# A change to a kernel

A Trainium2 kernel in Tile. Each change is traced through the code before it is run; then its result is given, and at the end why.

## The inputs

From the reference program:

~~~python
D_MODEL = 1024
BATCH = 1
SEQ = 256
DEPTH = 2
MEM_LEN = 256
CONV_WIDTH = 256
CONV_K = 3
RET_HEADS = 4
RET_QK_DIM = 64
RET_V_DIM = 128
RET_CHUNK = 128
RET_QK = RET_HEADS * RET_QK_DIM
RET_V = RET_HEADS * RET_V_DIM
ROPE_BASE = 10000.0
SG_GROUPS = 4
SG_GROUP_DIM = 64
SG_WIDTH = SG_GROUPS * SG_GROUP_DIM
SG_CHUNK = 128
N_BRANCH = 3
XA_HEADS = 4
XA_HEAD_DIM = D_MODEL // XA_HEADS
D_FF = -(-8 * D_MODEL // (3 * 256)) * 256
EPS = 1e-6
IN_WIDTHS = (CONV_WIDTH, CONV_WIDTH, CONV_WIDTH,
             RET_QK, RET_QK, RET_V, RET_V,
             2 * SG_WIDTH,
             N_BRANCH * D_MODEL)
IN_COLS = int(sum(IN_WIDTHS))
IN_SPLITS = [int(s) for s in np.cumsum(IN_WIDTHS)[:-1]]
kernel_name = "hybrid_conv_retention_sgu_xattn_block"
_drawn_inputs = setup_inputs
def setup_inputs(seed: int = 0) -> dict:
    key = jax.random.key(seed)
    ks = jax.random.split(key, 32)
    L = DEPTH
    f32 = jnp.float32
    def w(k, shape, fan_in):
        return jax.random.normal(k, shape, f32) * (fan_in ** -0.5)
    def gain(k, shape):
        return 1.0 + 0.02 * jax.random.normal(k, shape, f32)
    return {
        "x": jax.random.normal(ks[0], (BATCH, SEQ, D_MODEL), f32),
        "mem": jax.random.normal(ks[1], (BATCH, MEM_LEN, D_MODEL), f32),
        "norm_mix": gain(ks[2], (L, D_MODEL)),
        "w_in": w(ks[3], (L, D_MODEL, IN_COLS), D_MODEL),
        "conv_w": 0.5 * jax.random.normal(ks[4], (L, CONV_K, CONV_WIDTH), f32),
        "w_a_out": w(ks[5], (L, CONV_WIDTH, D_MODEL), CONV_WIDTH),
        "ret_gn": gain(ks[6], (L, RET_V)),
        "w_b_out": w(ks[7], (L, RET_V, D_MODEL), RET_V),
        "sg_ln": gain(ks[8], (L, SG_WIDTH)),
        "sg_w": w(ks[9], (L, SG_GROUPS, SG_CHUNK, SG_CHUNK), SG_CHUNK),
        "sg_b": 1.0 + 0.1 * jax.random.normal(ks[10], (L, SG_GROUPS, SG_CHUNK), f32),
        "w_c_out": w(ks[11], (L, SG_WIDTH, D_MODEL), SG_WIDTH),
        "w_o": w(ks[12], (L, D_MODEL, D_MODEL), D_MODEL),
        "norm_xa": gain(ks[13], (L, D_MODEL)),
        "norm_mem": gain(ks[14], (L, D_MODEL)),
        "xa_q": w(ks[15], (L, D_MODEL, D_MODEL), D_MODEL),
        "xa_k": w(ks[16], (L, D_MODEL, D_MODEL), D_MODEL),
        "xa_v": w(ks[17], (L, D_MODEL, D_MODEL), D_MODEL),
        "xa_o": w(ks[18], (L, D_MODEL, D_MODEL), D_MODEL),
        "norm_ffn": gain(ks[19], (L, D_MODEL)),
        "w1": w(ks[20], (L, D_MODEL, D_FF), D_MODEL),
        "w3": w(ks[21], (L, D_MODEL, D_FF), D_MODEL),
        "w2": w(ks[22], (L, D_FF, D_MODEL), D_FF),
        "final_norm": gain(ks[23], (D_MODEL,)),
    }
def setup_inputs(seed=0):
    import zlib
    import numpy as np
    out = dict(_drawn_inputs(seed))
    spreads = {}
    factors = {'ret_gn': 6.311,
     'sg_ln': 8.0,
     'norm_xa': 8.0,
     'norm_mem': 8.0,
     'norm_ffn': 3.065,
     'final_norm': 2.906}
    for name, (base, spread) in spreads.items():
        noise = np.random.default_rng([zlib.crc32(name.encode()), seed]).standard_normal(out[name].shape)
        drawn = base * np.exp(spread * noise) if base else spread * noise
        out[name] = __import__('jax').numpy.asarray(drawn.astype(out[name].dtype))
    for name, factor in factors.items():
        out[name] = (out[name] * factor).astype(out[name].dtype)
    return out
~~~

## The kernel

This version passes the check below.

~~~python
import math
from contextlib import ExitStack
import numpy as np
import concourse.bass as bass
import concourse.tile as tile
from concourse import mybir
from concourse.masks import make_identity
from concourse._compat import with_exitstack
F32 = mybir.dt.float32
F32R = mybir.dt.float32r
AF = mybir.ActivationFunctionType
ALU = mybir.AluOpType
AX = mybir.AxisListType
P = 128
D = 1024
S = 256
L = 2
KT = D // P
FF = 2816
FT = FF // P
EPS = 1e-6
TW = 1024
LAYER_COLS = 163840
NPAR = 48
WARM = 9
AHEAD = 1
IN = dict(ax=0, ac=256, ab=512, q=768, k=1024, v=1280, g=1792, z=2304, gates=2816)
class InOrder:
    def __init__(self, tc, engine):
        self.tc, self.engine, self.last = tc, engine, None
    def __getattr__(self, name):
        def issue(*args, **kwargs):
            ins = getattr(self.engine, name)(*args, **kwargs)
            ins = getattr(ins, "ins", ins)
            if self.last is not None:
                self.tc.add_manual_dep(
                    ins, self.last, mybir.DependencyInfo(mybir.DependencyClass.NoSync, mybir.DependencyReason.DATA),
                    reason="issue order")
            self.last = ins.name
            return ins
        return issue
@with_exitstack
def decoder_trunk(ctx: ExitStack, tc: tile.TileContext, a, out):
    nc = tc.nc
    V, A, G, T = nc.vector, nc.scalar, nc.gpsimd, InOrder(tc, nc.tensor)
    const = ctx.enter_context(tc.tile_pool(name="const", bufs=1))
    res = ctx.enter_context(tc.tile_pool(name="res", bufs=1))
    wts = ctx.enter_context(tc.tile_pool(name="wts", bufs=3))
    wrk = ctx.enter_context(tc.tile_pool(name="wrk", bufs=2))
    psm = ctx.enter_context(tc.tile_pool(name="psm", bufs=2, space=bass.MemoryType.PSUM))
    pss = ctx.enter_context(tc.tile_pool(name="pss", bufs=4, space=bass.MemoryType.PSUM))
    def tt(e, o, x, y, op):
        e.tensor_tensor(o, x, y, op=op)
    def f32(t):
        return t.bitcast(F32)
    def mid(t, n):
        return t.unsqueeze(1).broadcast_to([t.shape[0], n, t.shape[1]])
    ws = a["ws"]
    tiles = ws.shape[0]
    state = dict(pos=0, loaded=0)
    ready = []
    later = []
    def fetch():
        n = state["loaded"]
        if n == tiles:
            return
        state["loaded"] = n + 1
        raw = wts.tile([P, TW], F32, tag="raw", name=f"raw{n}", bufs=5)
        hi = wts.tile([P, TW], F32R, tag="hi", name=f"hi{n}", bufs=4)
        lo = wts.tile([P, TW], F32R, tag="lo", name=f"lo{n}", bufs=4)
        w = TW if n else TW // 2
        for c in range(0, TW, w):
            sl = slice(c, c + w)
            nc.sync.dma_start(raw[:, sl], ws[n, :, sl])
            A.activation(hi[:, sl], raw[:, sl], AF.Copy)
            tt(V, lo[:, sl], raw[:, sl], f32(hi[:, sl]), ALU.subtract)
        if n >= 4 and later:
            later.pop(0)()
        ready.append((hi, lo))
    def weights(cols):
        pos = state["pos"]
        while state["loaded"] <= min(pos // TW + AHEAD, tiles - 1):
            fetch()
        o = pos % TW
        state["pos"] = pos + cols
        hi, lo = ready[pos // TW]
        return hi[:, o:o + cols], lo[:, o:o + cols]
    def chunk_T(xs, kt, name, hooks=None, ps=None, ks=None):
        if ps is None:
            ps = psm.tile([P, 2, 2, S], F32, tag="mm", name=name)
        for k in ks or range(kt):
            if hooks and k in hooks:
                hooks[k]()
            wh, wl = weights(2 * P)
            x = xs(k)
            for i in range(2):
                c = slice(i * P, (i + 1) * P)
                T.matmul(ps[:, i].rearrange("p t s -> p (t s)"), wh[:, c], x.rearrange("p t s -> p (t s)"),
                         start=(k == 0), stop=False, skip_group_check=True)
                T.matmul(ps[:, i, 1], wl[:, c], x[:, 0], start=False, stop=(k == kt - 1), skip_group_check=True)
        return ps
    def chunk_N(xs, name, hooks=None, n=512):
        ps = psm.tile([P, 2, 512], F32, tag="mm", name=name)
        for k in range(KT):
            if hooks and k in hooks:
                hooks[k]()
            wh, wl = weights(n)
            x = xs(k)
            for b in range(2):
                sl = slice(b * P, (b + 1) * P)
                T.matmul(ps[:, b, 0:n], x[:, 1, sl], wh, start=(k == 0), stop=False)
                T.matmul(ps[:, b, 0:n], x[:, 0, sl], wh, start=False, stop=False)
                T.matmul(ps[:, b, 0:n], x[:, 0, sl], wl, start=False, stop=(k == KT - 1))
        return ps[:, :, 0:n]
    def chunk_y(xs, kt, name, n=2):
        ps = pss.tile([P, 2, S], F32, tag="sm", name=name)
        for k in range(kt):
            wh, wl = weights(n * P)
            x = xs(k)
            for i in range(n):
                c = slice(i * P, (i + 1) * P)
                T.matmul(ps[:, i], wh[:, c], x[:, 0], start=(k == 0 and i == 0), stop=False, skip_group_check=True)
                T.matmul(ps[:, i], wh[:, c], x[:, 1], start=False, stop=False, skip_group_check=True)
                T.matmul(ps[:, i], wl[:, c], x[:, 0], start=False, stop=(k == kt - 1 and i == n - 1),
                         skip_group_check=True)
        return ps
    def of(t, k0=0):
        return lambda k: t[:, k0 + k]
    def summed(ps):
        t = wrk.tile([P, 2, S], F32, tag="ev", name="ev", bufs=4)
        A.activation(t, ps[:, :, 1], AF.Copy)
        tt(V, t, ps[:, :, 0], t, ALU.add)
        return t
    def split(hl, x, scale=None):
        hi, lo = (hl[:, 0], hl[:, 1]) if len(hl.shape) == 3 else (hl[:, :, 0], hl[:, :, 1])
        if scale is None:
            A.activation(hi, x, AF.Copy)
            tt(V, lo, x, f32(hi), ALU.subtract)
        else:
            A.activation(hi, x, AF.Copy, scale=scale)
            V.scalar_tensor_tensor(lo, x, scale, f32(hi), ALU.mult, ALU.subtract)
    xT = res.tile([P, KT, S], F32, name="xT")
    xs = res.tile([P, KT, 2, S], F32R, name="xs")
    par = const.tile([P, L, NPAR], F32, name="par")
    A.dma_start(par, a["par"])
    ones = const.tile([P, P], F32, name="ones")
    V.memset(ones, 1.0)
    eps = const.tile([P, 1], F32, name="eps")
    V.memset(eps, EPS)
    A.activation(eps, eps, AF.Copy)
    warm = pss.tile([P, 512], F32, tag="sm", name="warm")
    for i in range(WARM):
        T.matmul(warm[:, 0:P], ones, ones, start=(i == 0), stop=(i == WARM - 1))
    ident = const.tile([P, P], F32, name="ident")
    make_identity(nc, ident)
    cs = const.tile([P, 2, 2, 64], F32, name="cs")
    dec = const.tile([P, 4, S], F32, name="dec")
    tril = const.tile([P, P], F32, name="tril")
    sgg = const.tile([P, L, 256], F32, name="sgg")
    gfin = const.tile([P, KT], F32, name="gfin")
    for t, n in ((cs, "cs"), (dec, "dec"), (tril, "tril"), (gfin, "gfin")):
        later.append(lambda t=t, n=n: nc.sync.dma_start(t, a[n]))
    later.append(lambda: nc.sync.dma_start(sgg, a["sgg"].partition_broadcast(P)))
    def param(l, name):
        o, n = dict(g_mix=(0, 8), g_xa=(8, 8), g_mem=(16, 8), g_ffn=(24, 8), gn=(32, 4),
                    conv=(36, 6), sgb=(42, 4))[name]
        return par[:, l, o:o + n]
    def add_squares(acc, x, first):
        sq = wrk.tile([P, 2, S], F32, tag="sq", name="sq", bufs=2)
        tt(G, sq, x, x, ALU.mult)
        if first:
            tt(G, acc, sq[:, 0], sq[:, 1], ALU.add)
        else:
            for i in range(2):
                tt(G, acc, acc, sq[:, i], ALU.add)
    def rstd_cols(accs, name):
        ps = pss.tile([P, 2], F32, tag="sm", name=f"{name}_ps")
        for i, acc in enumerate(accs):
            for b in range(2):
                T.matmul(ps[:, b:b + 1], acc[:, b * P:(b + 1) * P], ones[:, 0:1],
                         start=(i == 0 and b == 0), stop=(i == len(accs) - 1 and b == 1), skip_group_check=True)
        rn = wrk.tile([P, 4], F32, tag="rn", name=name, bufs=3)
        r, v = rn[:, 0:2], rn[:, 2:4]
        V.tensor_scalar(v, ps, 1.0 / D, EPS, ALU.mult, ALU.add)
        A.activation(r, v, AF.Sqrt)
        V.reciprocal(r, r)
        tt(V, v, v, r, ALU.mult)
        V.scalar_tensor_tensor(v, v, -0.5, r, ALU.mult, ALU.mult)
        V.scalar_tensor_tensor(r, v, 1.5, r, ALU.add, ALU.mult)
        return r
    def rows(rn, name):
        ps = pss.tile([P, S], F32, tag="sm", name=name)
        for b in range(2):
            T.transpose(ps[:, b * P:(b + 1) * P], rn[:, b:b + 1].broadcast_to([P, P]), ident)
        return ps
    def rows_kept(rn, name, rb=None):
        if rb is None:
            rb = wrk.tile([P, S], F32, tag="rb", name=name, bufs=2)
        A.activation(rb, rows(rn, f"{name}_ps"), AF.Copy)
        return rb
    def prepare(j, acc, gain):
        for n in (2 * j, 2 * j + 1):
            split(xs[:, n], xT[:, n], gain[:, n:n + 1])
        add_squares(acc, xT[:, 2 * j:2 * j + 2], j == 0)
    def new_acc(name):
        return wrk.tile([P, S], F32, tag="acc", name=name, bufs=2)
    def residual(ps, j):
        x = xT[:, 2 * j:2 * j + 2]
        tt(V, x, ps[:, :, 1], x, ALU.add)
        tt(V, x, ps[:, :, 0], x, ALU.add)
    def transposes(src, f, name):
        ps = pss.tile([P, 2, S], F32, tag="sm", name=f"{name}{f}")
        for i in range(2):
            for b in range(2):
                T.transpose(ps[:, i, b * P:(b + 1) * P], src[:, b, (f + i) * P:(f + i + 1) * P], ident)
        return ps
    acc = new_acc("acc0")
    for j in range(4):
        nc.sync.dma_start(xT[:, 2 * j:2 * j + 2], a["xT"][:, 2 * j:2 * j + 2])
        prepare(j, acc, param(0, "g_mix"))
        fetch()
    rm = const.tile([P, S], F32, name="rm")
    for l in range(L):
        mb = wrk.tile([P, 11, 512], F32, tag="B", name=f"mixb{l}", bufs=1)
        mm_ = wrk.tile([P, 8, 512], F32, tag="M", name=f"mixm{l}", bufs=1)
        mo = wrk.tile([P, 8, 2, S], F32R, tag="op", name=f"mo{l}", bufs=2)
        def pair(x):
            return x.rearrange("p b (h d) -> p b h d", h=8)
        qk = chunk_N(of(xs), f"qk{l}")
        nrm = {}
        def mix_cols():
            nrm["rn"] = rstd_cols([acc], f"rn_mix{l}")
        def mix_rows():
            nrm["rb"] = rows_kept(nrm["rn"], f"rb_mix{l}")
        vv = chunk_N(of(xs), f"v{l}", {2: mix_cols, 6: mix_rows})
        rn, rb = nrm["rn"], nrm["rb"]
        r2 = wrk.tile([P, S], F32, tag="r2", name=f"r2{l}", bufs=1)
        tt(G, r2, rb, rb, ALU.mult)
        t, ra, rbb = pair(mb[:, 0:2]), pair(mb[:, 2:4]), pair(mb[:, 4:6])
        for b in range(2):
            A.activation(t[:, b].rearrange("p h d -> p (h d)"), qk[:, b], AF.Copy, scale=rn[:, b:b + 1])
            tt(G, ra[:, b], t[:, b], mid(cs[:, b, 0], 8), ALU.mult)
            tt(G, rbb[:, b, :, 0:32], t[:, b, :, 32:64], mid(cs[:, b, 1, 0:32], 8), ALU.mult)
            tt(G, rbb[:, b, :, 32:64], t[:, b, :, 0:32], mid(cs[:, b, 1, 32:64], 8), ALU.mult)
            tt(G, ra[:, b], ra[:, b], rbb[:, b], ALU.add)
        vs = mm_[:, 0:2]
        for b in range(2):
            A.activation(vs[:, b], vv[:, b], AF.Copy, scale=rn[:, b:b + 1])
        zz = chunk_N(of(xs), f"z{l}")
        zt = mb[:, 8:10]
        for b in range(2):
            A.activation(zt[:, b], zz[:, b], AF.Gelu_apprx_tanh, scale=rn[:, b:b + 1])
        qkT = mb[:, 6:8].rearrange("p i (f s) -> p i f s", f=2)
        for i in range(2):
            A.activation(qkT[:, i], transposes(ra.rearrange("p b h d -> p b (h d)"), 2 * i, f"qkT{l}"), AF.Copy)
        wm = wrk.tile([P, 4, P], F32, tag="wm", name="wm", bufs=1)
        nc.sync.dma_start(wm, a["wsT"][:, l])
        tt(G, wm, wm, mid(tril, 4), ALU.mult)
        st6 = wrk.tile([P, 2, 6], F32, tag="st6", name="st6")
        mv2 = wrk.tile([P, 2, 2], F32, tag="mv2", name="mv2")
        for b in range(2):
            V.bn_stats(st6[:, b], zt[:, b, 256:512])
            V.bn_aggr(mv2[:, b], st6[:, b])
        rs2 = wrk.tile([P, 2], F32, tag="rs2", name="rs2")
        A.activation(rs2, mv2[:, :, 1], AF.Sqrt, bias=eps)
        V.reciprocal(rs2, rs2)
        vn = mm_[:, 7].rearrange("p (b d) -> p b d", b=2)
        for b in range(2):
            V.tensor_scalar(vn[:, b], zt[:, b, 256:512], mv2[:, b, 0:1], rs2[:, b:b + 1], ALU.subtract, ALU.mult)
        tt(G, vn, vn, mid(sgg[:, l], 2), ALU.mult)
        gg = chunk_N(of(xs), f"g{l}")
        sg = mm_[:, 5:7]
        for b in range(2):
            A.activation(sg[:, b], gg[:, b], AF.Silu, scale=rn[:, b:b + 1])
        scT = mm_[:, 2:5].rearrange("p i s -> p (i s)").rearrange("p (h s) -> p h s", h=4)
        for h in range(4):
            ps = pss.tile([P, 512], F32, tag="sm", name=f"sc{l}_{h}")
            r = slice(64 * (h % 2), 64 * (h % 2) + 64)
            hp = h // 2
            T.matmul(ps[:, 0:256], qkT[r, 1, hp, 0:P], qkT[r, 0, hp, :], start=True, stop=True)
            T.matmul(ps[:, 256:384], qkT[r, 1, hp, P:S], qkT[r, 0, hp, P:S], start=True, stop=True)
            tt(V, scT[:, h, 0:256], ps[:, 0:256], dec[:, h], ALU.mult)
            tt(V, scT[:, h, 256:384], ps[:, 256:384], dec[:, h, 0:P], ALU.mult)
        tx = summed(chunk_T(of(xs), KT, f"ax{l}"))
        vm = pss.tile([P, 4, 2, 64], F32, tag="sm", name=f"vm{l}")
        for g in range(4):
            T.matmul(vm[:, g], wm[:, g], vn[:, :, g * 64:(g + 1) * 64], start=True, stop=True)
        su = mb[:, 10].rearrange("p (b d) -> p b d", b=2)
        for g in range(4):
            sl = slice(g * 64, (g + 1) * 64)
            V.scalar_tensor_tensor(su[:, :, sl], vm[:, g], param(l, "sgb")[:, g:g + 1], zt[:, :, sl], ALU.add, ALU.mult)
        zp = wrk.tile([P, 2, S + 2], F32, tag="zp", name="zp", bufs=1)
        G.memset(zp[:, :, 0:2], 0.0)
        tt(G, tx, tx, mid(r2, 2), ALU.mult)
        tc_ = summed(chunk_T(of(xs), KT, f"ac{l}"))
        tt(G, zp[:, :, 2:], tc_, tx, ALU.mult)
        yc = mb[:, 5].rearrange("p (i s) -> p i s", i=2)
        cw = param(l, "conv")
        for i in range(2):
            V.tensor_scalar_mul(yc[:, i], zp[:, i, 2:], cw[:, 4 + i:5 + i])
            V.scalar_tensor_tensor(yc[:, i], zp[:, i, 1:S + 1], cw[:, 2 + i:3 + i], yc[:, i], ALU.mult, ALU.add)
            V.scalar_tensor_tensor(yc[:, i], zp[:, i, 0:S], cw[:, i:i + 1], yc[:, i], ALU.mult, ALU.add)
        rr = mb[:, 0:2].rearrange("p b (h d) -> p b h d", h=4)
        st8 = wrk.tile([P, 8, 6], F32, tag="st8", name="st8")
        mv8 = wrk.tile([P, 8, 2], F32, tag="mv8", name="mv8")
        rs8 = wrk.tile([P, 8], F32, tag="rs8", name="rs8")
        os_ = []
        for b in range(2):
            ps = pss.tile([P, 512], F32, tag="sm", name=f"o{l}_{b}")
            os_.append(ps)
            for h in range(4):
                hs = slice(h * P, (h + 1) * P)
                T.matmul(ps[:, hs], scT[:, h, b * P:(b + 1) * P], vs[:, 0, hs], start=True, stop=(b == 0))
                if b:
                    T.matmul(ps[:, hs], scT[:, h, 256:384], vs[:, 1, hs], start=False, stop=True)
            for h in range(4):
                V.bn_stats(st8[:, 4 * b + h], ps[:, h * P:(h + 1) * P])
                V.bn_aggr(mv8[:, 4 * b + h], st8[:, 4 * b + h])
        A.activation(rs8, mv8[:, :, 1], AF.Sqrt, bias=eps)
        V.reciprocal(rs8, rs8)
        for b in range(2):
            for h in range(4):
                i = 4 * b + h
                V.tensor_scalar(rr[:, b, h], os_[b][:, h * P:(h + 1) * P], mv8[:, i, 0:1], rs8[:, i:i + 1],
                                ALU.subtract, ALU.mult)
            rv = rr[:, b].rearrange("p h d -> p (h d)")
            tt(G, rv, rv, sg[:, b], ALU.mult)
        tb = summed(chunk_T(of(xs), KT, f"ab{l}"))
        tt(G, tb, tb, mid(rb, 2), ALU.mult)
        tt(G, yc, yc, tb, ALU.mult)
        split(mo[:, 0:2], yc)
        split(mo[:, 6:8], transposes(su, 0, f"suT{l}"))
        gs = wrk.tile([P, 24, S], F32, tag="A", name=f"gs{l}", bufs=1)
        for c in range(12):
            t = summed(chunk_T(of(xs), KT, f"gt{l}_{c}"))
            tt(V, t, t, mid(rb, 2), ALU.mult)
            A.activation(gs[:, 2 * c:2 * c + 2], t, AF.Sigmoid)
            if c == 2 and l == 0:
                macc = new_acc("macc")
                for j in range(4):
                    m2 = wrk.tile([P, 2, S], F32, tag="pp", name="m2", bufs=2)
                    nc.sync.dma_start(m2, a["memT"][:, 2 * j:2 * j + 2])
                    add_squares(macc, m2, j == 0)
            if c == 5 and l == 0:
                rm_n = rstd_cols([macc], "rm_n")
            if c == 6:
                if l == 0:
                    rows_kept(rm_n, "rm", rm)
                mmt = wrk.tile([P, KT, 2, S], F32R, tag="M", name=f"mmt{l}", bufs=1)
            if 6 <= c < 10:
                j = c - 6
                m2 = wrk.tile([P, 2, S], F32, tag="pp", name="m2", bufs=2)
                nc.sync.dma_start(m2, a["memT"][:, 2 * j:2 * j + 2])
                tt(G, m2, m2, mid(rm, 2), ALU.mult)
                for n in range(2):
                    split(mmt[:, 2 * j + n], m2[:, n], param(l, "g_mem")[:, 2 * j + n:2 * j + n + 1])
            if c == 1:
                for i in range(2):
                    ps = transposes(rr.rearrange("p b h d -> p b (h d)"), 2 * i, f"rT{l}")
                    for j in range(2):
                        f = 2 * i + j
                        split(mo[:, 2 + f], ps[:, j], param(l, "gn")[:, f:f + 1])
        mg = wrk.tile([P, 8, 2, S], F32R, tag="op", name=f"mg{l}", bufs=2)
        for c in range(4):
            ev = []
            for br, (k0, kn) in enumerate(((0, 2), (2, 4), (6, 2))):
                ps = chunk_y(of(mo, k0), kn, f"y{l}_{c}_{br}")
                e = wrk.tile([P, 2, S], F32, tag="ev", name="ye", bufs=4)
                tt(V, e, ps, gs[:, 8 * br + 2 * c: 8 * br + 2 * c + 2], ALU.mult)
                ev.append(e)
            tt(G, ev[0], ev[0], ev[1], ALU.add)
            tt(V, ev[0], ev[0], ev[2], ALU.add)
            split(mg[:, 2 * c:2 * c + 2], ev[0])
        kv = wrk.tile([P, 8, 2, S], F32R, tag="A", name=f"kT{l}", bufs=1)
        def keys(j, hooks=None):
            split(kv[:, 2 * j:2 * j + 2], summed(chunk_T(of(mmt), KT, f"k{l}_{j}", hooks=hooks)))
        keys(0)
        acc = new_acc(f"acc_xa{l}")
        for j in range(4):
            residual(chunk_T(of(mg), KT, f"wo{l}_{j}"), j)
            prepare(j, acc, param(l, "g_xa"))
        rs = wrk.tile([P, 2, 2], F32, tag="rs", name=f"rs{l}", bufs=1)
        def xa_cols():
            rn = rstd_cols([acc], f"rn_xa{l}")
            V.tensor_scalar_mul(rs[:, 0], rn, 1.0 / 16.0)
            V.tensor_scalar_mul(rs[:, 1], rn, -1.0 / 16.0)
        for j in range(1, 4):
            keys(j, {2: xa_cols} if j == 3 else None)
        qx = wrk.tile([P, 8, 2, S], F32R, tag="op", name=f"qx{l}", bufs=2)
        pt = wrk.tile([P, 8, 2, S], F32R, tag="op", name=f"pt{l}", bufs=2)
        vt = wrk.tile([P, 2, 2, D], F32R, tag="B", name=f"vt{l}", bufs=1)
        pps = {}
        def scores(h):
            ps = pss.tile([P, 2, S], F32, tag="sm", name=f"s{l}_{h}")
            for b in range(2):
                sl = slice(b * P, (b + 1) * P)
                for d in range(2):
                    n = 2 * h + d
                    T.matmul(ps[:, b], qx[:, n, 0, sl], kv[:, n, 0], start=(d == 0), stop=False)
                    T.matmul(ps[:, b], qx[:, n, 1, sl], kv[:, n, 0], start=False, stop=False)
                    T.matmul(ps[:, b], qx[:, n, 0, sl], kv[:, n, 1], start=False, stop=(d == 1))
            mx = wrk.tile([P, 2], F32, tag="mx", name="mx", bufs=4)
            V.reduce_max(mx, ps, axis=AX.X)
            tt(V, mx, mx, rs[:, 1], ALU.mult)
            pp = wrk.tile([P, 2, S], F32, tag="pp", name="pp", bufs=2)
            sm = wrk.tile([P, 2], F32, tag="sm2", name="sm2", bufs=4)
            for b in range(2):
                A.activation(pp[:, b], ps[:, b], AF.Exp, bias=mx[:, b:b + 1], scale=rs[:, 0, b:b + 1],
                             accum_out=sm[:, b:b + 1])
            V.reciprocal(sm, sm)
            for b in range(2):
                V.tensor_scalar_mul(pp[:, b], pp[:, b], sm[:, b:b + 1])
            pps[h] = pp
        def turned(h):
            split(pt[:, 2 * h:2 * h + 2], transposes(pps[h], 0, f"pT{l}_{h}"))
        def values(c, n, hooks):
            ps = chunk_N(of(mmt), f"xv{l}_{c}", hooks, n)
            A.activation(vt[:, :, 0, c:c + n], ps, AF.Copy)
            tt(V, vt[:, :, 1, c:c + n], ps, f32(vt[:, :, 0, c:c + n]), ALU.subtract)
        ox = wrk.tile([P, 8, 2, S], F32R, tag="op", name=f"ox{l}", bufs=2)
        def weighted(h):
            ps = pss.tile([P, 2, S], F32, tag="sm", name=f"av{l}_{h}")
            for d in range(2):
                ns = slice((2 * h + d) * P, (2 * h + d + 1) * P)
                for b in range(2):
                    m = 2 * h + b
                    T.matmul(ps[:, d], vt[:, b, 0, ns], pt[:, m, 0], start=(b == 0), stop=False)
                    T.matmul(ps[:, d], vt[:, b, 0, ns], pt[:, m, 1], start=False, stop=False)
                    T.matmul(ps[:, d], vt[:, b, 1, ns], pt[:, m, 0], start=False, stop=(b == 1))
            split(ox[:, 2 * h:2 * h + 2], ps)
        def at(**kw):
            fs = dict(s=scores, t=turned, w=weighted)
            return {int(k[1:]): (lambda f=fs[v[0]], h=int(v[1]): f(h)) for k, v in kw.items()}
        qhooks = [None, None, at(k4="s0"), at(k4="s1", k6="t0")]
        for j in range(4):
            split(qx[:, 2 * j:2 * j + 2], summed(chunk_T(of(xs), KT, f"q{l}_{j}", hooks=qhooks[j])))
        values(0, 512, at(k1="s2", k2="t1", k4="s3", k6="t2"))
        values(512, 256, at(k2="t3", k6="w0"))
        values(768, 256, at(k4="w1"))
        xo = [None, None]
        for c in range(2):
            weighted(2 + c)
            xo[c] = chunk_T(of(ox), KT, f"xo{l}_{c}", ks=range(0, 4))
        acc = new_acc(f"acc_ffn{l}")
        for j in range(4):
            if j < 2:
                ps = chunk_T(of(ox), KT, f"xo{l}_{j}", ps=xo[j], ks=range(4, KT))
            else:
                ps = chunk_T(of(ox), KT, f"xo{l}_{j}")
            residual(ps, j)
            prepare(j, acc, param(l, "g_ffn"))
        half = FT // 2
        a2 = [wrk.tile([P, half, 2, S], F32R, tag=t, name=f"a{t}{l}", bufs=1) for t in ("A", "B")]
        def hidden(k):
            return a2[k // half][:, k % half]
        def ffn_cols():
            nrm["rn"] = rstd_cols([acc], f"rn_ffn{l}")
        def ffn_rows():
            nrm["rb"] = rows_kept(nrm["rn"], f"rb_ffn{l}")
        def gated(t, c):
            tt(G, t, t, mid(nrm["rb"], 2), ALU.mult)
            A.activation(t[:, 0], t[:, 0], AF.Silu)
            tt(G, t[:, 0], t[:, 0], t[:, 1], ALU.mult)
            split(hidden(c), t[:, 0])
        hooks = {2: {0: ffn_cols}, 3: {0: ffn_rows}}
        ts = []
        part = [chunk_T(of(xs), KT, f"f{l}_{c}", ks=range(0, KT - 2)) for c in range(2)]
        for c in range(FT):
            if c < 2:
                ps = chunk_T(of(xs), KT, f"f{l}_{c}", ps=part[c], ks=range(KT - 2, KT))
            else:
                ps = chunk_T(of(xs), KT, f"f{l}_{c}", hooks=hooks.get(c))
            ts.append(summed(ps))
            if c >= 3:
                while len(ts) > 1:
                    gated(ts.pop(0), c - len(ts))
        gated(ts[0], FT - 1)
        acc = new_acc(f"acc_out{l}")
        if l + 1 < L:
            for j in range(4):
                residual(chunk_T(hidden, FT, f"w2{l}_{j}"), j)
                prepare(j, acc, param(l + 1, "g_mix"))
    for j in range(3):
        residual(chunk_T(hidden, FT, f"w2_{j}"), j)
        add_squares(acc, xT[:, 2 * j:2 * j + 2], j == 0)
    lastsq = wrk.tile([P, 2, S], F32, tag="sq", name="lastsq", bufs=2)
    table = wrk.tile([P, 1], F32, tag="table", name="table", bufs=1)
    A.activation(table, acc[:, 0:1], AF.Sqrt)
    for n in (6, 7):
        ps = chunk_y(hidden, FT, f"w2_{n}", 1)
        tt(V, xT[:, n], ps[:, 0], xT[:, n], ALU.add)
        tt(V, lastsq[:, n - 6], xT[:, n], xT[:, n], ALU.mult)
        if n == 6:
            tt(G, acc, acc, lastsq[:, 0], ALU.add)
            for m in range(7):
                V.tensor_scalar_mul(xT[:, m], xT[:, m], gfin[:, m:m + 1])
    rp = rows(rstd_cols([acc, lastsq[:, 1]], "rn_fin"), "rb_fin")
    for i, (n0, n1) in enumerate(((0, 1), (1, 3), (3, 5), (5, 7), (7, 8))):
        for n in range(n0, n1):
            if n < 7:
                tt(V, xT[:, n], xT[:, n], rp, ALU.mult)
            else:
                V.scalar_tensor_tensor(xT[:, n], xT[:, n], gfin[:, n:n + 1], rp, ALU.mult, ALU.mult)
        (nc.sync if i % 2 == 0 else A).dma_start(out[:, n0:n1], xT[:, n0:n1])
def _tables():
    f = np.float32
    half = 32
    inv = f(10000.0) ** (-np.arange(half, dtype=f) / f(half))
    ang = (np.arange(S, dtype=f)[:, None] * inv[None, :]).astype(f).astype(np.float64)
    c, s = np.cos(ang), np.sin(ang)
    cs = np.stack([np.concatenate([c, c], 1), np.concatenate([-s, s], 1)], 1).astype(f)
    cs = cs.reshape(2, P, 2, 64).transpose(1, 0, 2, 3)
    lg = np.log(1.0 - np.exp2(-5.0 - np.arange(4)))
    m, cc = np.arange(P)[:, None], np.arange(S)[None, :]
    d = np.where(cc >= m, np.exp(lg[:, None, None] * np.maximum(cc - m, 0)), 0.0) * 0.125
    dec = d.transpose(1, 0, 2).astype(f)
    tril = (np.arange(P)[None, :] >= np.arange(P)[:, None]).astype(f)
    return np.ascontiguousarray(cs), np.ascontiguousarray(dec), tril
def _rows(w, width):
    k, n = w.shape
    return w.reshape(k // P, P, n // width, width).transpose(1, 2, 0, 3).reshape(P, -1)
def _stream(x, l):
    w = x["w_in"][l]
    c = lambda n, m: w[:, IN[n]:IN[n] + m]
    parts = [_rows(c(n, 512), 512) for n in ("q", "v", "z", "g")]
    parts += [_rows(c(n, 256), 256) for n in ("ax", "ac", "ab")] + [_rows(c("gates", 3 * D), 256)]
    br = [_rows(x[n][l], 256).reshape(P, 4, -1) for n in ("w_a_out", "w_b_out", "w_c_out")]
    parts.append(np.concatenate(br, 2).reshape(P, -1))
    k = _rows(x["xa_k"][l], 256).reshape(P, 4, -1)
    o = _rows(x["xa_o"][l], 256).reshape(P, 8, -1)
    parts += [k[:, 0], _rows(x["w_o"][l], 256), k[:, 1:].reshape(P, -1), _rows(x["xa_q"][l], 256),
              _rows(x["xa_v"][l][:, :512], 512), _rows(x["xa_v"][l][:, 512:], 256), o[:, [0, 2, 1, 3, 4, 5, 6, 7]].reshape(P, -1)]
    w13 = np.stack([_rows(x[n][l], P).reshape(P, FT, KT, P) for n in ("w1", "w3")], 3)
    w13 = w13.reshape(P, FT, KT, 256)
    parts += [w13[:, :2, :KT - 2].reshape(P, -1), w13[:, :2, KT - 2:].reshape(P, -1), w13[:, 2:].reshape(P, -1)]
    w2 = x["w2"][l]
    parts += [_rows(w2, 256)] if l + 1 < L else [_rows(w2[:, :768], 256), _rows(w2[:, 768:], P)]
    s = np.concatenate(parts, 1)
    assert s.shape[1] == LAYER_COLS, s.shape
    return s.reshape(P, -1, TW).transpose(1, 0, 2)
def _cols(v):
    return v.reshape(L, -1, P).transpose(2, 0, 1)
def kernel(**inputs):
    import concourse.bacc as _bacc
    from concourse.bass_utils import run_bass_kernel_spmd as _run
    x = {n: np.asarray(v) for n, v in inputs.items()}
    cs, dec, tril = _tables()
    par = [_cols(x[n]) for n in ("norm_mix", "norm_xa", "norm_mem", "norm_ffn", "ret_gn")]
    par.append(_cols(x["conv_w"].reshape(L, -1)))
    par.append(x["sg_b"].transpose(2, 0, 1))
    par = np.concatenate(par, 2)
    par = np.concatenate([par, np.zeros((P, L, NPAR - par.shape[2]), np.float32)], 2)
    tok = lambda t: t[0].T.reshape(KT, P, S).transpose(1, 0, 2)
    arrays = {
        "ws": np.concatenate([_stream(x, l) for l in range(L)], 0),
        "xT": tok(x["x"]),
        "memT": tok(x["mem"]),
        "par": par,
        "gfin": x["final_norm"].reshape(KT, P).T,
        "cs": cs,
        "dec": dec,
        "tril": tril,
        "wsT": x["sg_w"].transpose(3, 0, 1, 2),
        "sgg": x["sg_ln"],
    }
    arrays = {n: np.ascontiguousarray(v) for n, v in arrays.items()}
    nc = _bacc.Bacc("TRN2", target_bir_lowering=False, num_devices=1)
    aps = {n: nc.dram_tensor(f"in_{n}", v.shape, mybir.dt.from_np(v.dtype), kind="ExternalInput").ap()
           for n, v in arrays.items()}
    out = nc.dram_tensor("out_0", (P, KT, S), F32, kind="ExternalOutput").ap()
    with tile.TileContext(nc, schedule_with_timeline_sim=True) as tc:
        decoder_trunk(tc, aps, out)
    r = _run(nc, [{f"in_{n}": v for n, v in arrays.items()}], core_ids=[0])
    o = r.results[0]["out_0"]
    return np.ascontiguousarray(o.transpose(1, 0, 2).reshape(D, S).T).reshape(1, S, D)
~~~

## The check

Each version is built for the chip and then run in the instruction-level simulator with its race detector on. The run must end, and the outputs must be finite and agree with the reference within bounds. A version can fail by a data race, a semaphore race, a deadlock, NaN or inf, wrong values, a read of memory that it has not written, or a refusal by the build. The simulator fills memory that was never written with NaN and refuses most reads of bytes that still belong to an earlier tile. Tile gives a tile its slot at its first write; tiles of one tag take their slots in the order in which the code first writes them, while other ready work may be reordered; a deadlock over slots is found when the kernel is built.

## Change 1, to the kernel above

~~~diff
--- before.py
+++ after.py
@@ -99,18 +99,25 @@
                          start=(k == 0), stop=False, skip_group_check=True)
                 T.matmul(ps[:, i, 1], wl[:, c], x[:, 0], start=False, stop=(k == kt - 1), skip_group_check=True)
         return ps
-    def chunk_N(xs, name, hooks=None, n=512):
+    def chunk_N(xs, name, hooks=None, n=512, kt=KT, tail=0):
         ps = psm.tile([P, 2, 512], F32, tag="mm", name=name)
-        for k in range(KT):
+        def add(k, b, wh, wl):
+            x, sl = xs(k), slice(b * P, (b + 1) * P)
+            T.matmul(ps[:, b, 0:n], x[:, 0, sl], wh, start=(k == 0), stop=False)
+            T.matmul(ps[:, b, 0:n], x[:, 1, sl], wh, start=False, stop=False)
+            T.matmul(ps[:, b, 0:n], x[:, 0, sl], wl, start=False, stop=(k == kt - 1))
+        for k in range(kt - tail):
             if hooks and k in hooks:
                 hooks[k]()
             wh, wl = weights(n)
-            x = xs(k)
-            for b in range(2):
-                sl = slice(b * P, (b + 1) * P)
-                T.matmul(ps[:, b, 0:n], x[:, 1, sl], wh, start=(k == 0), stop=False)
-                T.matmul(ps[:, b, 0:n], x[:, 0, sl], wh, start=False, stop=False)
-                T.matmul(ps[:, b, 0:n], x[:, 0, sl], wl, start=False, stop=(k == KT - 1))
+            for b in range(2):
+                add(k, b, wh, wl)
+        last = []
+        for b in range(2):
+            for i in range(tail):
+                if b == 0:
+                    last.append(weights(n))
+                add(kt - tail + i, b, *last[i])
         return ps[:, :, 0:n]
     def chunk_y(xs, kt, name, n=2):
         ps = pss.tile([P, 2, S], F32, tag="sm", name=name)
@@ -157,8 +164,7 @@
     dec = const.tile([P, 4, S], F32, name="dec")
     tril = const.tile([P, P], F32, name="tril")
     sgg = const.tile([P, L, 256], F32, name="sgg")
-    gfin = const.tile([P, KT], F32, name="gfin")
-    for t, n in ((cs, "cs"), (dec, "dec"), (tril, "tril"), (gfin, "gfin")):
+    for t, n in ((cs, "cs"), (dec, "dec"), (tril, "tril")):
         later.append(lambda t=t, n=n: nc.sync.dma_start(t, a[n]))
     later.append(lambda: nc.sync.dma_start(sgg, a["sgg"].partition_broadcast(P)))
     def param(l, name):
@@ -463,6 +469,19 @@
             tt(G, t[:, 0], t[:, 0], t[:, 1], ALU.mult)
             split(hidden(c), t[:, 0])
         hooks = {2: {0: ffn_cols}, 3: {0: ffn_rows}}
+        if l + 1 == L:
+            gfin = dec.rearrange("p h s -> p (h s)")
+            nc.sync.dma_start(gfin, a["gfin"].partition_broadcast(P))
+            xn = wrk.tile([P, 2, D], F32, tag="M", name="xn", bufs=1)
+            sq2 = wrk.tile([P, 512], F32, tag="zp", name="sq2", bufs=1)
+            def natural(b, h):
+                ps = pss.tile([P, 512], F32, tag="sm", name=f"xn{b}_{h}")
+                for i in range(4):
+                    T.transpose(ps[:, i * P:(i + 1) * P], xT[:, 4 * h + i, b * P:(b + 1) * P], ident)
+                A.activation(xn[:, b, 512 * h:512 * h + 512], ps, AF.Copy)
+            for b in range(2):
+                for h in range(2):
+                    hooks[5 + 3 * (2 * b + h)] = {0: lambda b=b, h=h: natural(b, h)}
         ts = []
         part = [chunk_T(of(xs), KT, f"f{l}_{c}", ks=range(0, KT - 2)) for c in range(2)]
         for c in range(FT):
@@ -475,33 +494,35 @@
                 while len(ts) > 1:
                     gated(ts.pop(0), c - len(ts))
         gated(ts[0], FT - 1)
-        acc = new_acc(f"acc_out{l}")
         if l + 1 < L:
+            acc = new_acc(f"acc_out{l}")
             for j in range(4):
                 residual(chunk_T(hidden, FT, f"w2{l}_{j}"), j)
                 prepare(j, acc, param(l + 1, "g_mix"))
-    for j in range(3):
-        residual(chunk_T(hidden, FT, f"w2_{j}"), j)
-        add_squares(acc, xT[:, 2 * j:2 * j + 2], j == 0)
-    lastsq = wrk.tile([P, 2, S], F32, tag="sq", name="lastsq", bufs=2)
-    table = wrk.tile([P, 1], F32, tag="table", name="table", bufs=1)
-    A.activation(table, acc[:, 0:1], AF.Sqrt)
-    for n in (6, 7):
-        ps = chunk_y(hidden, FT, f"w2_{n}", 1)
-        tt(V, xT[:, n], ps[:, 0], xT[:, n], ALU.add)
-        tt(V, lastsq[:, n - 6], xT[:, n], xT[:, n], ALU.mult)
-        if n == 6:
-            tt(G, acc, acc, lastsq[:, 0], ALU.add)
-            for m in range(7):
-                V.tensor_scalar_mul(xT[:, m], xT[:, m], gfin[:, m:m + 1])
-    rp = rows(rstd_cols([acc, lastsq[:, 1]], "rn_fin"), "rb_fin")
-    for i, (n0, n1) in enumerate(((0, 1), (1, 3), (3, 5), (5, 7), (7, 8))):
-        for n in range(n0, n1):
-            if n < 7:
-                tt(V, xT[:, n], xT[:, n], rp, ALU.mult)
-            else:
-                V.scalar_tensor_tensor(xT[:, n], xT[:, n], gfin[:, n:n + 1], rp, ALU.mult, ALU.mult)
-        (nc.sync if i % 2 == 0 else A).dma_start(out[:, n0:n1], xT[:, n0:n1])
+    ss = wrk.tile([P, 2, 2], F32, tag="ss", name="ss", bufs=1)
+    sv = wrk.tile([P, 2, 2], F32, tag="sv", name="sv", bufs=1)
+    A.activation(sv[:, 0], par[:, 0, 0:2], AF.Sqrt)
+    for c in range(2):
+        cl = slice(512 * c, 512 * c + 512)
+        ps = chunk_N(hidden, f"w2_{c}", n=512, kt=FT, tail=8 * c)
+        for b in range(2):
+            tt(V, xn[:, b, cl], ps[:, b], xn[:, b, cl], ALU.add)
+            A.activation(sq2, xn[:, b, cl], AF.Square, accum_out=ss[:, b, c:c + 1])
+            if c == 0:
+                tt(G, xn[:, b, cl], xn[:, b, cl], gfin[:, cl], ALU.mult)
+                continue
+            r, v = sv[:, b, 0:1], sv[:, b, 1:2]
+            tt(V, v, ss[:, b, 0:1], ss[:, b, 1:2], ALU.add)
+            V.tensor_scalar(v, v, 1.0 / D, EPS, ALU.mult, ALU.add)
+            A.activation(r, v, AF.Sqrt)
+            V.reciprocal(r, r)
+            tt(V, v, v, r, ALU.mult)
+            V.scalar_tensor_tensor(v, v, -0.5, r, ALU.mult, ALU.mult)
+            V.scalar_tensor_tensor(r, v, 1.5, r, ALU.add, ALU.mult)
+            A.activation(xn[:, b, 0:512], xn[:, b, 0:512], AF.Copy, scale=r)
+            A.dma_start(out[:, b, 0:512], xn[:, b, 0:512])
+            V.scalar_tensor_tensor(xn[:, b, cl], xn[:, b, cl], r, gfin[:, cl], ALU.mult, ALU.mult)
+            nc.sync.dma_start(out[:, b, cl], xn[:, b, cl])
 def _tables():
     f = np.float32
     half = 32
@@ -534,7 +555,7 @@
     w13 = w13.reshape(P, FT, KT, 256)
     parts += [w13[:, :2, :KT - 2].reshape(P, -1), w13[:, :2, KT - 2:].reshape(P, -1), w13[:, 2:].reshape(P, -1)]
     w2 = x["w2"][l]
-    parts += [_rows(w2, 256)] if l + 1 < L else [_rows(w2[:, :768], 256), _rows(w2[:, 768:], P)]
+    parts.append(_rows(w2, 256 if l + 1 < L else 512))
     s = np.concatenate(parts, 1)
     assert s.shape[1] == LAYER_COLS, s.shape
     return s.reshape(P, -1, TW).transpose(1, 0, 2)
@@ -556,7 +577,7 @@
         "xT": tok(x["x"]),
         "memT": tok(x["mem"]),
         "par": par,
-        "gfin": x["final_norm"].reshape(KT, P).T,
+        "gfin": x["final_norm"],
         "cs": cs,
         "dec": dec,
         "tril": tril,
@@ -567,9 +588,9 @@
     nc = _bacc.Bacc("TRN2", target_bir_lowering=False, num_devices=1)
     aps = {n: nc.dram_tensor(f"in_{n}", v.shape, mybir.dt.from_np(v.dtype), kind="ExternalInput").ap()
            for n, v in arrays.items()}
-    out = nc.dram_tensor("out_0", (P, KT, S), F32, kind="ExternalOutput").ap()
+    out = nc.dram_tensor("out_0", (P, 2, D), F32, kind="ExternalOutput").ap()
     with tile.TileContext(nc, schedule_with_timeline_sim=True) as tc:
         decoder_trunk(tc, aps, out)
     r = _run(nc, [{f"in_{n}": v for n, v in arrays.items()}], core_ids=[0])
     o = r.results[0]["out_0"]
-    return np.ascontiguousarray(o.transpose(1, 0, 2).reshape(D, S).T).reshape(1, S, D)
+    return np.ascontiguousarray(o.transpose(1, 0, 2)).reshape(1, S, D)
~~~

### Trace

1. The diff, hunk by hunk.
- `chunk_N`: gains `kt` and `tail`; the first matmul uses `x[:, 0]`; the last `tail` k-steps run with b outermost, their weights kept in `last`. Touches psm tag "mm" and wts tags "raw", "hi", "lo".
- Constants: the tile `gfin` goes; `later` shrinks from five loads to four.
- Last layer's FFN: `gfin` becomes a view of `dec`, reloaded by DMA; new `xn` (tag "M"), `sq2` (tag "zp"); `natural` hooks at c = 5, 8, 11, 14 use pss tag "sm".
- Ending: the `chunk_T`/`chunk_y` ending is replaced by two `chunk_N(hidden, ..., kt=FT, tail=8 * c)`; new `ss`, `sv`; four output DMAs.
- Host: last layer's `w2` in 512-wide rows, `gfin` flat, `out` shaped (P, 2, D).

2. `chunk_N` with `tail=0`. The loop is the old one with two addends swapped. `ps` is [P, 2, 512] fp32, so b = 0 and b = 1 are separate 2 KiB banks, each opened by its own `start=(k == 0)`. The existing callers compute the same sums.

3. Stream positions. `_rows(w2, 512)` gives 2 chunks × 22 k × 512 = 22528 columns, equal to 4 × 22 × 256, so `LAYER_COLS` = 163840 still holds. The stream has 2 × 160 = 320 tiles. The last `w2` starts at 327680 − 22528 = 305152 = tile 298, offset 0. Chunk c = 0 covers tiles 298 to 308 and c = 1 covers 309 to 319, two k-steps a tile. The order (chunk, k) matches the calls to `weights(n)`.

4. The tail for c = 1: `tail` = 8, main loop k = 0 to 13, tail k = 14 to 21.
- k = 13 sits in tile 309 + 6 = 315; its `weights` call fetches up to min(315 + 1, 319) = 316.
- k = 14, 15: tile 316; the call at k = 14 fetches 317.
- k = 16, 17: tile 317; fetches 318.
- k = 18, 19: tile 318; fetches 319.
- k = 20, 21: tile 319; `min(320, tiles - 1)` = 319, nothing more.
Then b = 1 reads `last[0..7]` again, tiles 316 to 319.

5. Do the slots suffice, or does the tail deadlock? `hi` and `lo` each have `bufs=4`. Tiles 316, 317, 318, 319 must all be live until the b = 1 pass ends: four tiles in four slots.
- Tile 319 needs a slot while 316 to 318 are held. That is the slot of 315, whose last readers are the k = 13 matmuls, which precede the tail in the `InOrder` chain. It frees without waiting on the tail.
- Tiles 318 and 317 need the releases of 314 and 313, which come earlier still.
- No tile 320 exists, because of the `min(..., tiles - 1)` clamp, so nothing asks for 316's slot during the tail.
- `raw` (`bufs=5`) is released after the Copy and the subtract in `fetch`.
The fit is exact and no cycle forms. With c = 0, `8 * c` = 0, so no weights are held across a further fetch there.

6. Accumulation flags in the tail. For b = 0 the group starts at k = 0 and stops at k = 21; b = 1 likewise, in the other bank. No `start=True` falls in the tail. The Trainium skill (PSUM — Partial Sum Buffer) states that a first matmul clears the written bits of its own bank only, so neither group disturbs the other. VectorE may read `ps[:, 0]` while TensorE still writes `ps[:, 1]`; these are different banks, so no collision arises.

7. `gfin` over `dec`. `dec` is [P, 4, 256], viewed as [P, 1024]; the source is the 1024-element `final_norm` broadcast over partitions, the form `sgg` uses with one dim fewer, fp32 to fp32, so no cast on the sync queue. The last reads of `dec` are `tt(V, scT[:, h, ...], ps..., dec[:, h], ...)` in layer 1, written earlier in the code. `gfin` is an access pattern on the same tile, so the write follows those reads as a tracked dependency. `if l + 1 == L` keeps the table intact through layer 0, for layer 1's reads. `later` still pops `cs`, `dec`, `tril`, `sgg` at fetches 4 to 7, one earlier for `sgg`, which is read far later.

8. `xn` in tag "M", `bufs=1`. Its size is 2 × 1024 × 4 = 8 KiB against 16 KiB for `mm_` and `mmt`, so the tag does not grow. The previous holder `mmt1` is last read in `values(768, ...)`, before the FFN. The first write of `xn` is the hook at c = 5, so the slot is free by then. `sq2` needs 2048 bytes against 2 × 258 × 4 = 2064 for `zp`, whose last reader is the layer-1 convolution. `ss` and `sv` add a few bytes while `gfin` and `table` leave.

9. The hooks. Keys are 5 + 3·(2b + h) = 5, 8, 11, 14, all in 2..21 and distinct from 2 and 3; each is `{0: ...}` and fires at k = 0 of `range(kt)`. Is `xT` final by then? The four `residual(ps, j)` calls after `xo` precede the FFN in the code, and the new ending never writes `xT`. Each transpose turns `xT[:, 4h + i, bP:(b+1)P]` (feature × token) into token × feature at `ps[:, iP:(i+1)P]`, so column 512h + 128i + p is feature (4h + i)·128 + p. Four fp32 transposes fill one bank without accumulating. The four (b, h) pairs cover all of `xn`. Each `ps` is freed by its ScalarE copy; the only other "sm" users in the FFN are the two norm tiles.

10. The final matmul. `hidden(k)` is [P, 2, S] with FF features on partitions; `x[:, 0, sl]` is the stationary 128 × 128 operand and `wh` the moving 512 columns, both float32r. The output is token × feature, matching `xn[:, b, cl]`. The terms hi·hi, lo·hi and hi·lo are the three kept before.

11. The final norm.
- c = 0: add the residual, Square into `sq2` with `accum_out=ss[:, b, 0]`, then GpSimd scales by `gfin[:, 0:512]`. Both GpSimd operands are SBUF. The Square reads `xn` before the GpSimd write in code order, a tracked dependency, so the sum is of unscaled values.
- c = 1: `ss[:, b, 1]` is written, `v` = sum/D + EPS, `r` = 1/sqrt(v), then the Newton step copied from `rstd_cols`. The first half gets `scale=r` (gain already applied); the second gets `r` then `gfin[:, cl]`.
All four `ss` elements are written before they are read.

12. Can `A.activation(sv[:, 0], par[:, 0, 0:2], AF.Sqrt)` give NaN? Those columns are `norm_mix`, 1 + 0.02·noise, positive. The values are overwritten by `v` and `r` for b = 0 before use; for b = 1 `v` is written first and `r` from it.

13. Removed block and output. `acc` is no longer read after `ffn_cols` in layer 1; tags "sq" and "acc" lose users only. The four DMAs write disjoint ranges that cover `out`, each after the last write of its part of `xn`. `o.transpose(1, 0, 2)` gives token b·128 + p. For psm, `w2_0` and `w2_1` take the two "mm" slots once the last FFN chunks are summed.

14. Weighing. No fault was followed to a failure. The riskiest new access is the second pass over `last[i]`, which holds four weight tiles at once; it is closed by `bufs=4` on `hi` and `lo` together with the clamp `min(pos // TW + AHEAD, tiles - 1)`. Next is the DMA over `dec`, closed by `if l + 1 == L`. The version is expected to pass.

Verdict before the run: it passes the check (chance of passing: 85 in 100).

### Result

The version passed the check.

## Why change 1 passed

A near version was refused by the build:

~~~text
ValueError: Not enough space for pool "wrk" with 120.28125 kb per partition, max_allocated=0 in MemoryType.SB. There was 117.9375 kb per partition left
  Pool allocated at kernel.py:49
  line 593, in kernel: decoder_trunk(tc, aps, out)
~~~

From that version to this one:

~~~diff
--- before.py
+++ after.py
@@ -165,9 +165,7 @@
     tril = const.tile([P, P], F32, name="tril")
     sgg = const.tile([P, L, 256], F32, name="sgg")
-    gfin = const.tile([P, D], F32, name="gfin")
     for t, n in ((cs, "cs"), (dec, "dec"), (tril, "tril")):
         later.append(lambda t=t, n=n: nc.sync.dma_start(t, a[n]))
-    for t, n in ((sgg, "sgg"), (gfin, "gfin")):
-        later.append(lambda t=t, n=n: nc.sync.dma_start(t, a[n].partition_broadcast(P)))
+    later.append(lambda: nc.sync.dma_start(sgg, a["sgg"].partition_broadcast(P)))
     def param(l, name):
         o, n = dict(g_mix=(0, 8), g_xa=(8, 8), g_mem=(16, 8), g_ffn=(24, 8), gn=(32, 4),
@@ -473,4 +471,6 @@
         hooks = {2: {0: ffn_cols}, 3: {0: ffn_rows}}
         if l + 1 == L:
+            gfin = dec.rearrange("p h s -> p (h s)")
+            nc.sync.dma_start(gfin, a["gfin"].partition_broadcast(P))
             xn = wrk.tile([P, 2, D], F32, tag="M", name="xn", bufs=1)
             sq2 = wrk.tile([P, 512], F32, tag="zp", name="sq2", bufs=1)
~~~

The tight spot is SBUF space. The natural-layout ending needs the final gain on every partition: 1024 fp32 values, 4 KiB a partition. The near version allocated it as `gfin = const.tile([P, D], F32, name="gfin")`. The rule comes from the message: a pool must fit in what the earlier pools leave, and `wrk` asked for 120.28125 kb with 117.9375 kb left, 2.34375 kb short.

The `wrk` figure follows from the code: 117 KiB of large tags, plus 3360 bytes for "zp" and the small tags, each slot padded to a multiple of 32 bytes. The two versions differ in no `wrk` tile.

`gfin = dec.rearrange("p h s -> p (h s)")` keeps this version right. `dec` is 4 × 256 fp32, exactly 4 KiB, so `const` shrinks by 4 KiB. By arithmetic that leaves 121.9375 kb and a margin of 1.65625 kb; no run prints these two figures. `xn` (8 KiB in the 16 KiB tag "M") and `sq2` (2048 bytes in the 2064-byte "zp") add nothing.

The reuse is safe because `if l + 1 == L` places the DMA after the last reads of `dec[:, h]`. The other exact fit is the tail, which holds tiles 316 to 319 in the `bufs=4` slots of `hi` and `lo`. Behaviour on the chip: not run.

The trace in hindsight. Steps 5, 7 and 8 decided it, but no step summed SBUF, so the 1.65625 kb margin and the purpose of the view over `dec` went unseen.

Step 5 has three false phrases. "no weights are held across a further fetch there": at k = 0 of c = 0, `weights` fetches tile 299 before the matmuls on 298. "live until the b = 1 pass ends": tile 316 is last read at `last[1]` of that pass; all four are live together only from the first write of tile 319 up to that read. "No tile 320 exists, because of the `min(..., tiles - 1)` clamp": the stream ends at tile 319 and `fetch` returns at `n == tiles`; the clamp only lets the `while` loop end, and step 14 credits it in the same way. In step 4, tile 316 is fetched by the call at k = 12, which already sits in tile 315; the call at k = 13 fetches nothing.

Step 11 assumed without saying so that `accum_out` overwrites `ss`; the passing kernel already uses `accum_out=sm[:, b:b + 1]` on a tile not written before, the result settles it for the simulator, and the build settles the slot fit.

To carry over. When a change in a Tile kernel needs a new broadcast constant or staging tile, add up the SBUF pools tag by tag (largest tile × `bufs`) before accepting it. Where the tile is laid over an existing one instead, check that the sizes fit and that the last read of the old contents precedes the new write.
